# A change to a kernel

A Trainium2 kernel in raw Bass. Each change is traced through the code before it is run; then its result is given, and at the end why.

## The inputs

From the reference program:

~~~python
D_MODEL = 1024
BATCH = 1
SEQ = 4096
DEPTH = 1
CHUNK = 64
GLA_WIDTH = D_MODEL // 2
GLA_HEADS = 4
GLA_DV = GLA_WIDTH // GLA_HEADS
GLA_DK = GLA_DV // 2
GLA_KW = GLA_HEADS * GLA_DK
GLA_LOWRANK = 16
GLA_GATE_NORM = 16.0
HG_WIDTH = D_MODEL // 2
HG_EXPAND = 128
HG_HEADS = HG_WIDTH // HG_EXPAND
HG_DK = HG_EXPAND
HG_DV = HG_WIDTH // HG_HEADS
IN_WIDTHS = [GLA_KW, GLA_KW, GLA_WIDTH, GLA_WIDTH, GLA_LOWRANK,
             HG_WIDTH, HG_WIDTH, HG_WIDTH, HG_WIDTH, 2 * D_MODEL]
IN_TOTAL = int(sum(IN_WIDTHS))
IN_SPLITS = [int(s) for s in np.cumsum(IN_WIDTHS)[:-1]]
EPS = 1e-6
LB_FLOOR = 1e-30
kernel_name = "hybrid_gla_hgrn2_chunk_causal_adaln"
_drawn_inputs = setup_inputs
def setup_inputs(seed: int = 0) -> dict:
    key = jax.random.key(seed)
    ks = jax.random.split(key, 16)
    D = D_MODEL
    nrm = jax.random.normal
    f32 = jnp.float32
    return {
        "x": nrm(ks[0], (BATCH, SEQ, D), f32),
        "c": nrm(ks[1], (BATCH, D), f32),
        "norm_w": 1.0 + 0.02 * nrm(ks[2], (DEPTH, D), f32),
        "ada_w": nrm(ks[3], (DEPTH, D, 3 * D), f32) * D ** -0.5,
        "ada_b": 0.02 * nrm(ks[4], (DEPTH, 3 * D), f32),
        "w_in": nrm(ks[5], (DEPTH, D, IN_TOTAL), f32) * D ** -0.5,
        "gla_wa2": nrm(ks[6], (DEPTH, GLA_LOWRANK, GLA_KW), f32) * GLA_LOWRANK ** -0.5,
        "gla_ba": 0.1 * nrm(ks[7], (DEPTH, GLA_KW), f32),
        "gla_norm_w": 1.0 + 0.02 * nrm(ks[8], (DEPTH, GLA_DV), f32),
        "hgrn_gamma": nrm(ks[9], (DEPTH, HG_WIDTH), f32),
        "hgrn_norm_w": 1.0 + 0.02 * nrm(ks[10], (DEPTH, HG_DV), f32),
        "merge_b": 0.02 * nrm(ks[11], (DEPTH, 2 * D), f32),
        "w_up_gla": nrm(ks[12], (DEPTH, GLA_WIDTH, D), f32) * GLA_WIDTH ** -0.5,
        "w_up_hgrn": nrm(ks[13], (DEPTH, HG_WIDTH, D), f32) * HG_WIDTH ** -0.5,
        "w_out": nrm(ks[14], (DEPTH, D, D), f32) * D ** -0.5,
        "final_norm_w": 1.0 + 0.02 * nrm(ks[15], (D,), f32),
    }
def setup_inputs(seed=0):
    import zlib
    import numpy as np
    out = dict(_drawn_inputs(seed))
    spreads = {}
    factors = {'norm_w': 4.44,
     'gla_ba': 2.875,
     'gla_norm_w': 8.0,
     'hgrn_norm_w': 8.0,
     'merge_b': 8.0,
     'final_norm_w': 2.846}
    for name, (base, spread) in spreads.items():
        noise = np.random.default_rng([zlib.crc32(name.encode()), seed]).standard_normal(out[name].shape)
        drawn = base * np.exp(spread * noise) if base else spread * noise
        out[name] = __import__('jax').numpy.asarray(drawn.astype(out[name].dtype))
    for name, factor in factors.items():
        out[name] = (out[name] * factor).astype(out[name].dtype)
    return out
~~~

## The kernel

This version passes the check below. Parts that the changes do not touch are left out, as marked.

~~~python
import concourse.bass as bass
from concourse import mybir
from contextlib import ExitStack
P = 128
D = 1024
KT = D // P
T = 512
NT = T // P
CHUNK = 64
NC_BLK = T // CHUNK
LR = 16
GKW = 256
GW = GKW + LR
HEADS = 4
EPS = 1e-6
RAW, RING = 4, 3
# ... lines 17 to 26 left out
UP_SLOT[_s] = KT - 1
_s += 1
OUT0 = _s
SLOTS = OUT0 + 8
UP_AT = {j: s for s, j in UP_SLOT.items()}
# ... lines 32 to 39 stand in the diff
class Signal:
    def __init__(self, sem, per, head=0):
        self.sem, self.per, self.head = sem, per, head
    def at(self, b, n):
        return b * self.per + (self.head + n)
def build(nc, x, mod_in, cols, rows, w_stream, ada, out):
# ... lines 46 to 49 left out
    with ctx:
        base = nc.sbuf_base
        top = [(base + 31) // 32 * 32]
        def sb(name, shape, dt, at=None):
            size = 4
            for n in shape[1:]:
                size *= n
            if at is None:
                at = top[0]
                top[0] = (at + size + 31) // 32 * 32
            return nc.alloc_sbuf_tensor_at(name, shape, dt, offset=at)
        def here():
            return top[0]
        def sem(name):
            return ctx.enter_context(nc.semaphore(name))
        def signal(name, per, head=0):
            return Signal(sem(name), per, head)
        h_at = here()
        h_hi = sb("h_hi", [P, KT, T], f32r)
        h_lo = sb("h_lo", [P, KT, T], f32r)
# ... lines 70 to 72 left out
        o_at = here()
        o_hi = sb("o_hi", [P, 2 * HEADS, T], f32r)
        o_lo = sb("o_lo", [P, 2 * HEADS, T], f32r)
        z_f = sb("z_f", [P, NT, 512], fp32, at=o_at)
        t1 = sb("t1", [P, NT, 512], fp32, at=o_at + 8192)
        pk = sb("pk", [P, NT, 512], fp32, at=o_at + 16384)
        y_g = sb("y_g", [P, NT, GKW], fp32, at=o_at + 24576)
        t3 = sb("t3", [P, NT, GKW], fp32, at=o_at + 28672)
        lf_lo = sb("lf_lo", [P, NT, 512], f32r, at=o_at)
# ... lines 82 to 88 stand in the diff
        kdec_h = sb("kdec_h", [P, NT, 512], fp32, at=m_at)
# ... lines 90 to 97 stand in the diff
        q_g = sb("q_g", [P, 2, T], fp32)
        oraw_at = here()
        o_tm = sb("o_tm", [P, NT, 2 * 512], fp32)
        xy = sb("xy", [P, NT, D], fp32, at=oraw_at)
# ... lines 102 to 104 left out
        gates_at = here()
# ... lines 106 to 111 stand in the diff
        row_bc = sb("row_bc", [P, 4, 512], fp32)
        c1, c2, c3 = row_bc[:, 0, :], row_bc[:, 1, :], row_bc[:, 2, :]
        ba_bc = row_bc[:, 3, 0:GKW]
        gate_bc = sb("gate_bc", [P, D], fp32)
        fnw_bc = sb("fnw_bc", [P, D], fp32)
        ident = sb("ident", [P, P], fp32)
        tri = sb("tri", [P, 2, P], f32r)
        ind = sb("ind", [P, 2, NT, NC_BLK], f32r)
        masks = sb("masks", [P, 2, P + NT * NC_BLK], fp32, at=h_at)
        wa2 = sb("wa2", [LR, GKW], fp32)
# ... lines 122 to 131 stand in the diff
        rstd = sb("rstd", [P, 2, 16], fp32)
        x_ss = sb("x_ss", [P, NT], fp32)
        x_rs = sb("x_rs", [P, NT], fp32)
# ... lines 135 to 139 left out
        A = [bank(f"A{i}") for i in range(4)]
# ... lines 141 to 146 stand in the diff
        slot_done = signal("slot_done", SLOTS)
# ... lines 148 to 157 left out
        mg_used = signal("mg_used", 16, 16)
        up_used = signal("up_used", 8)
        m_hi_done = signal("m_hi_done", 8)
        m_split = signal("m_split", 8)
        out_used = signal("out_used", 8, 8)
# ... lines 163 to 181 left out
        rstd_ready = signal("rstd_ready", 8)
        o_scaled, og_ready = signal("o_scaled", 8), signal("og_ready", 8)
        oT_done = signal("oT_done", 8)
        o_hi_done, o_split = signal("o_hi_done", 8), signal("o_split", 8)
        xn_in = [signal(f"xn_in{r}", 32) for r in range(2)]
        x_sq = signal("x_sq", 4)
        x_rstd = signal("x_rstd", 4)
        x_normed = signal("x_normed", 4)
        xT_done = signal("xT_done", 4)
        h_affine0, h_affine1 = signal("h_affine0", 4), signal("h_affine1", 4)
        h_hi_done, h_split = signal("h_hi_done", 4), signal("h_split", 4)
        xy_in = signal("xy_in", 16)
        y_sum = signal("y_sum", 4)
        y_sq, y_rstd, y_ready = signal("y_sq", 4), signal("y_rstd", 4), signal("y_ready", 4)
# ... lines 196 to 204 stand in the diff
                eng.wait_ge(a_done.sem, a_done.at(b, 3 * group + t + 1))
# ... lines 206 to 209 left out
        def _(sp):
            def load_w(s):
                r = s % RAW
                sp.dma_start(w_raw[:, r, 0:slot_width(s)],
                             w_stream[s, :, 0:slot_width(s)]).then_inc(raw_in[r].sem, 16)
# ... lines 215 to 243 stand in the diff
                        sp.wait_ge(w_split.sem, w_split.at(b, s + 1))
                        load_w((s + RAW) % SLOTS)
                    if s == 38:
                        sp.wait_ge(slot_done.sem, slot_done.at(b, UP_AT[0] + 1))
# ... lines 248 to 251 left out
                    if s in (52, 53) and not last:
                        sp.wait_ge(xT_done.sem, xT_done.at(b + 1, s - 51))
                        load_x(b + 1, s - 50)
                for t in range(NT):
                    sp.wait_ge(y_ready.sem, y_ready.at(b, t + 1))
                    sp.dma_start(out[bass.ds(b * T + t * P, P), :], xy[:, t, :]).then_inc(out_stored.sem, 16)
# ... lines 258 to 260 left out
            sp.wait_ge(out_stored.sem, out_stored.at(NB, 0))
        @block.gpsimd
        def _(pool):
            links = [0]
            def link(ins):
                links[0] += 1
                ins.then_inc(pool_link, 1)
                pool.wait_ge(pool_link, links[0])
# ... lines 269 to 289 left out
            def inverse_root(dst, src, ready):
                k = dst.shape[1]
                nc.gpsimd.tensor_tensor(dst, src, eps_t[:, 0:k], ALU.add).then_inc(pool_pow, 1)
                pw[0] += 1
                pool.wait_ge(pool_pow, pow_base(pw[0]))
                nc.gpsimd.tensor_tensor(dst, dst, mhalf[:, 0:k], ALU.pow).then_inc(ready.sem, 1)
            pow_base = lambda n: n
# ... lines 297 to 313 stand in the diff
                nonlocal pow_base
                pw[0] = 0
                pow_base = lambda n: b * PER + (head + n)
                for i in range(8):
                    fam, t = divmod(i, 4)
# ... lines 319 to 332 stand in the diff
            with pool.Fori(0, NB - 1) as b:
# ... lines 334 to 336 left out
        def _(act):
            AF = nc.scalar.activation
            link_at = [None, 0, 0]
            def link(ins):
                link_at[1] += 1
                ins.then_inc(act_link, 1)
                act.wait_ge(act_link, link_at[0] * ACT_LINKS + (link_at[2] + link_at[1])
                            if link_at[0] is not None else link_at[1])
            def split_hi(b, s):
# ... lines 346 to 388 stand in the diff
                link(AF(buf, buf, ACT.Exp, scale=-1.0))
                AF(buf, buf, ACT.Ln, bias=1.0).then_inc(signals.sem, 1)
            flat = lambda t: t[:, :, :].rearrange("p t n -> p (t n)")
            def body(b, last):
                link_at[0], link_at[1] = b, 0
                for s in range(SLOTS):
                    if s == F0 + 3:
                        for t in range(NT):
                            wait_tile(act, b, 0, t, s)
                            AF(z_f[:, t, :], A[t][:, :], ACT.Copy).then_inc(f_copied.sem, 1)
                    if s == GK0 + 1:
                        for t in range(NT):
                            wait_tile(act, b, 1, t, s)
                            AF(gklr[:, t, :], A[t][:, 0:GW], ACT.Copy).then_inc(gk_copied.sem, 1)
                    if s == I0 + 3:
                        for t in range(NT):
                            wait_tile(act, b, 2, t, s)
                            AF(v_h[:, t, :], A[t][:, :], ACT.Copy).then_inc(i_copied.sem, 1)
# ... lines 407 to 473 left out
                    if s == 17:
                        act.wait_ge(gend_done.sem, gend_done.at(b, 1))
                        AF(a_rows[:, 0:512], R[0][0:NC_BLK, :], ACT.Exp).then_inc(a_rows_ready.sem, 1)
                        AF(a_rows[:, 512:768], R[1][0:NC_BLK, 0:GKW], ACT.Exp).then_inc(a_rows_ready.sem, 1)
                    for i in range(8):
                        if s == STEP_AT[i] + 1:
                            fam, t = divmod(i, 4)
# ... lines 481 to 483 left out
                            AF(o_tm[:, t, fam * 512:(fam + 1) * 512], O_BANK[i][:, :],
                               ACT.Copy).then_inc(o_copied.sem, 1)
# ... lines 486 to 488 left out
                            AF(h_tmp[:, 0:4, :].rearrange("p a n -> p (a n)"),
# ... lines 490 to 499 stand in the diff
                    if not last:
# ... lines 501 to 515 stand in the diff
                            act.wait_ge(y_sum.sem, y_sum.at(b, t + 1))
                            link(AF(gates[:, 1, :, :].rearrange("p a n -> p (a n)"), xy[:, t, :], ACT.Square, scale=D ** -0.5,
                                    accum_out=y_ss[:, t:t + 1]))
                            nc.scalar.activation(small[:, 1:2], y_ss[:, t:t + 1], ACT.Copy).then_inc(y_sq.sem, 1)
# ... lines 520 to 524 left out
        def _(dve):
            V = nc.vector
            link_at = [None, 0, 0]
            def link(ins):
                link_at[1] += 1
                ins.then_inc(dve_link, 1)
                dve.wait_ge(dve_link, link_at[0] * DVE_LINKS + (link_at[2] + link_at[1])
                            if link_at[0] is not None else link_at[1])
            def split_lo(b, s):
                dve.wait_ge(w_hi_done.sem, w_hi_done.at(b, s + 1))
# ... lines 535 to 557 stand in the diff
            link(V.tensor_tensor(c1, c2, c2, ALU.subtract))
# ... lines 559 to 594 stand in the diff
            def body(b, last):
                link_at[0], link_at[1] = b, 0
                for s in range(SLOTS):
                    if s in (GZ0 + 3, HZ0 + 3):
                        fam = (s - GZ0) // 4
                        for t in range(NT):
                            dve.wait_ge(z_sig.sem, z_sig.at(b, 4 * fam + t + 1))
                            V.tensor_tensor(v_g[:, t, :], A[t][:, :], v_g[:, t, :],
                                            ALU.mult).then_inc(z_used.sem, 1)
                    if s in (OUT0 + 3, OUT0 + 7):
# ... lines 605 to 607 left out
                        for t in range(NT):
                            wait_tile(dve, b, 6 + n, t, s)
                            cols_ = slice(n * 512, (n + 1) * 512)
                            y_tmp = q_g[:, t % 2, :]
                            V.tensor_tensor(y_tmp, A[t][:, :], gate_bc[:, cols_], ALU.mult).then_inc(out_used.sem, 1)
                            dve.wait_ge(out_used.sem, out_used.at(b, 4 * n + t + 1))
                            ins = V.tensor_tensor(xy[:, t, cols_], xy[:, t, cols_], y_tmp, ALU.add)
# ... lines 615 to 694 left out
                    for i in range(8):
                        if s == STEP_AT[i]:
                            fam, t = divmod(i, 4)
                            dve.wait_ge(dS_done.sem, dS_done.at(b, i + 1))
                            for c in range(2):
                                n = 2 * t + c
                                for g in range(4):
                                    if fam == 0:
                                        p, r = divmod(g, 2)
                                        rows_ = slice(64 * r, 64 * r + 64)
                                        ins = V.scalar_tensor_tensor(
# ... lines 706 to 709 left out
                                    else:
                                        ins = V.scalar_tensor_tensor(
# ... lines 712 to 716 left out
                                else:
                                    ins.then_inc(S_ready.sem, 1)
                                    dve.wait_ge(S_ready.sem, S_ready.at(b, i + 1))
                    for i in range(8):
                        if s == STEP_AT[i] + 1:
                            fam, t = divmod(i, 4)
                            dve.wait_ge(o_sq.sem, o_sq.at(b, i + 1))
                            V.tensor_reduce(out=ssq[:, fam, 4 * t:4 * t + 4], in_=h_tmp[:, 0:4, :],
                                            axis=AX.X, op=ALU.add).then_inc(ssq_done.sem, 1)
                    for i in range(8):
                        fam, t = divmod(i, 4)
                        o_tile = o_tm[:, t, fam * 512:(fam + 1) * 512]
                        if s == STEP_AT[i] + 2:
                            dve.wait_ge(rstd_ready.sem, rstd_ready.at(b, i + 1))
                            heads = o_tile.rearrange("p (h n) -> p h n", h=HEADS)
                            V.tensor_tensor(heads, heads, rstd[:, fam, 4 * t:4 * t + 4].unsqueeze(2)
                                            .broadcast_to([P, HEADS, P]), ALU.mult).then_inc(o_scaled.sem, 1)
                        if s == OG_AT[i]:
                            dve.wait_ge(o_scaled.sem, o_scaled.at(b, i + 1))
# ... lines 736 to 760 stand in the diff
                            V.scalar_tensor_tensor(out=xy[:, t, :], in0=xy[:, t, :], scalar=y_rs[:, t:t + 1],
                                                   in1=fnw_bc[:, :], op0=ALU.mult,
                                                   op1=ALU.mult).then_inc(y_ready.sem, 1)
# ... lines 764 to 766 left out
            body(NB - 1, True)
# ... lines 768 to 807 stand in the diff
                        k = part * k_per + kk
                        for n, (ia, iw) in enumerate(PASSES):
                            last = mm(A[t][:, 0:width], src[ia][:, k, t * P:(t + 1) * P],
                                      w_[iw][:, s % RING, kk * width:(kk + 1) * width],
# ... lines 812 to 892 left out
            def outputs(b, i):
                fam, t = divmod(i, 4)
# ... lines 895 to 899 left out
                dst = O_BANK[i]
# ... lines 901 to 909 left out
            def o_transpose(b, i):
                fam, t = divmod(i, 4)
                pe.wait_ge(og_ready.sem, og_ready.at(b, i + 1))
                if i == 0:
                    pe.wait_ge(z_used.sem, z_used.at(b, 8))
# ... lines 915 to 923 stand in the diff
                if s == 6:
                    pe.wait_ge(gk_copied.sem, gk_copied.at(b, 4))
                    for t in range(NT):
                        last = tr(R[0][0:LR, t * P:(t + 1) * P], gklr[:, t, GKW:GW], ident[:, :])
# ... lines 928 to 944 left out
                if s == 16:
                    pe.wait_ge(grev_h_used.sem, grev_h_used.at(b, 4))
                    pe.wait_ge(la_split.sem, la_split.at(b, 1))
                    for t in range(NT):
                        dst = R[t // 2][:, (t % 2) * GKW:(t % 2 + 1) * GKW]
# ... lines 950 to 960 left out
                if s == 19:
                    for i in range(6):
                        last = tr(R[0][:, i * NC_BLK:(i + 1) * NC_BLK], a_rows[:, i * P:(i + 1) * P],
                                  ident[0:NC_BLK, 0:NC_BLK])
                    last.then_inc(aT_done.sem, 1)
# ... lines 966 to 988 stand in the diff
                body(b, False)
            body(NB - 1, True)
def layout(np, inp):
    x = np.ascontiguousarray(inp["x"])
    n = x.shape[1]
    w = inp["w_in"][0]
    at, part = 0, {}
# ... lines 996 to 1013 left out
    for s, (j, g) in MG_SLOT.items():
        put(s, part["mg"][:, g * D + j * P:g * D + (j + 1) * P])
    up = np.concatenate([inp["w_up_gla"][0], inp["w_up_hgrn"][0]], 0)
    for s, j in UP_SLOT.items():
        put(s, up[:, j * P:(j + 1) * P])
# ... lines 1019 to 1025 stand in the diff
            "w_stream": stream, "ada": ada}
def kernel(**inputs):
# ... lines 1028 to 1030 left out
    inp = {k: np.asarray(v) for k, v in inputs.items()}
# ... lines 1032 to 1041 left out
~~~

## The check

Each version is built for the chip and then run in the instruction-level simulator with its race detector on. The run must end, and the outputs must be finite and agree with the reference within bounds. A version can fail by a data race, a semaphore race, a deadlock, NaN or inf, wrong values, a read of memory that it has not written, or a refusal by the build. The simulator fills memory that was never written with NaN and refuses most reads of bytes that still belong to an earlier tile. The race detector takes semaphore waits and drains, with what follows from them, as order. Queue order serves between TensorE's matmuls and transposes, except in the row-tile case below; on another engine it does not order a compute instruction's write after an earlier compute instruction's read, whatever the distance. It also counts as data races, when nothing orders them, two engines on one PSUM bank and 32-partition quadrant, reads included; two matmuls from different row tiles of one tiling mode into one bank and quadrant; and two Pool instructions in which different Q7 cores both read or both write the same 16 partitions, the cores being counted from each operand's start partition. A wait on an engine's compute instruction covers its earlier compute instructions. Most reads of SBUF or PSUM bytes last written under another tensor's name are refused, padding included.

## Change 1, to the kernel above

~~~diff
--- before.py
+++ after.py
@@ -32,8 +32,10 @@
 MG_AT = {v: s for s, v in MG_SLOT.items()}
 STEP_AT = [GZ0 + i for i in range(8)]
 OG_AT = [24, 24, 25, 26, 28, 28, 29, 29]
-XT_AT = [50, 51, 53, 55]
+OT_AT = [28, 28, 28, 28, 29, 29, 30, 30]
+XT_AT = [49, 50, 53, 54]
 assert SLOTS == 60 and SLOTS % RAW == 0 and SLOTS % RING == 0
+ADA_DVE = [5, 5, 5, 6, 3, 3]
 ACT_LINKS, DVE_LINKS = 14, 23
 def slot_width(s):
     return SLOT_W if GK0 <= s < I0 else 1024
@@ -82,7 +84,6 @@
         lf_hi = sb("lf_hi", [P, NT, 512], f32r, at=o_at + 8192)
         la_lo = sb("la_lo", [P, NT, GKW], f32r, at=o_at + 24576)
         la_hi = sb("la_hi", [P, NT, GKW], f32r, at=o_at + 28672)
-        ada_w = sb("ada_w", [P, 2, KT, 512], fp32, at=o_at)
         m_at = here()
         m_hi = sb("m_hi", [P, KT, T], f32r)
         m_lo = sb("m_lo", [P, KT, T], f32r)
@@ -90,8 +91,10 @@
         v_h = sb("v_h", [P, NT, 512], fp32, at=m_at + 8192)
         v_g = sb("v_g", [P, NT, 512], fp32, at=m_at + 16384)
         gklr = sb("gklr", [P, NT, GW], fp32, at=m_at + 24576)
-        mod_bc = sb("mod_bc", [P, 3 * D], fp32, at=m_at)
-        ada_b = sb("ada_b", [P, 3 * D], fp32, at=m_at + 12288)
+        ada_w = [sb(f"ada_w{n}", [P, KT, 512], fp32, at=at)
+                 for n, at in enumerate((o_at, o_at + 16384, h_at + 16384, m_at + 16384))]
+        mod_row = sb("mod_row", [P, 2 * D], fp32, at=m_at)
+        gate_b = sb("gate_b", [P, D], fp32, at=m_at + 8192)
         q_at = here()
         q_h = sb("q_h", [P, HEADS, T], fp32)
         xn = sb("xn", [P, 2, D], fp32, at=q_at)
@@ -106,6 +109,7 @@
         gates = sb("gates", [P, 2, 2, T], fp32)
         lrT = sb("lrT", [LR, T], fp32, at=gates_at)
         kexp = sb("kexp", [P, NT, GKW], fp32, at=gates_at + 4096)
+        h_tmp2 = sb("h_tmp2", [P, KT, P], fp32, at=gates_at + 4096)
         h_tmp_at = here()
         h_tmp = sb("h_tmp", [P, KT, P], fp32)
         a_rows = sb("a_rows", [NC_BLK, 768], fp32, at=h_tmp_at)
@@ -122,10 +126,12 @@
         n_cols = cols.shape[1]
         col = sb("col", [P, n_cols], fp32)
         cT, norm_w, merge_b, nw = col[:, 0:8], col[:, 8:16], col[:, 16:32], col[:, 32:34]
+        ada_b = col[:, 34:50]
         a_col = sb("a_col", [P, KT], fp32)
         s_col = sb("s_col", [P, 2 * KT], fp32)
         small = sb("small", [P, 8], fp32)
         c_act = sb("c_act", [P, KT], fp32)
+        one = sb("one", [P, 1], fp32)
         mhalf = sb("mhalf", [P, 16], fp32)
         eps_t = sb("eps_t", [P, 16], fp32)
         ssq = sb("ssq", [P, 2, 16], fp32)
@@ -141,6 +147,7 @@
         F = [bank(f"F{i}") for i in range(2)]
         R = [bank(f"R{i}") for i in range(2)]
         O_BANK = [F[0], F[1], F[0], F[1], F[0], F[1], F[1], R[0]]
+        OT_BANK = A + R + A[0:2]
         raw_in = [signal(f"raw_in{r}", SLOTS // RAW * 16) for r in range(RAW)]
         w_hi_done = signal("w_hi_done", SLOTS)
         w_split = signal("w_split", SLOTS)
@@ -196,9 +203,11 @@
         out_stored = signal("out_stored", 64, 64)
         act_link, dve_link = sem("act_link"), sem("dve_link")
         const_in, pool_link, consts = sem("const_in"), sem("pool_link"), sem("consts")
-        ada_in = [sem("ada_in0"), sem("ada_in1")]
-        ada_pe, ada_dve, c_ready, modT, mod_ready = (sem("ada_pe"), sem("ada_dve"), sem("c_ready"),
-                                                     sem("modT"), sem("mod_ready"))
+        col_in = sem("col_in")
+        ada_in = [[sem(f"ada_in{n}{half}") for half in "ab"] for n in range(4)]
+        ada_sum, ada_pe, mod_copied, modT, mod_col, gate_done, c_ready, mod_ready = (
+            sem("ada_sum"), sem("ada_pe"), sem("mod_copied"), sem("modT"), sem("mod_col"),
+            sem("gate_done"), sem("c_ready"), sem("mod_ready"))
         act_pre, dve_pre, pool_pow = sem("act_pre"), sem("dve_pre"), sem("pool_pow")
         def wait_tile(eng, b, group, t, s):
             if t < 3:
@@ -215,29 +224,37 @@
             def load_x(nb, t):
                 sp.dma_start(xn[:, t % 2, :],
                              x[bass.ds(nb * T + t * P, P), :]).then_inc(xn_in[t % 2].sem, 16)
+            def load_first_x(t):
+                sp.dma_start(xy[:, t, :], x[t * P:(t + 1) * P, :]).then_inc(xn_in[t % 2].sem, 16)
+            def load_ada(n):
+                for half in range(2):
+                    ks = slice(4 * half, 4 * half + 4)
+                    sp.dma_start(ada_w[n % 4][:, ks, :], ada[n, :, half * 2048:(half + 1) * 2048]
+                                 .rearrange("p (k n) -> p k n", k=4)).then_inc(ada_in[n % 4][half], 16)
+            def load_row(dst, at):
+                sp.dma_start(dst, rows[0:1, at:at + dst.shape[1]].partition_broadcast(P)
+                             .rearrange("p a n -> p (a n)")).then_inc(const_in, 16)
             sp.sem_inc(out_stored.sem, 64)
-            sp.dma_start(col[:, :], cols[:, :]).then_inc(const_in, 16)
-            sp.dma_start(row_bc[:, 0, :], rows[0:1, 0:512].partition_broadcast(P)
-                         .rearrange("p a n -> p (a n)")).then_inc(const_in, 16)
-            sp.dma_start(ba_bc, rows[0:1, 512:512 + GKW].partition_broadcast(P)
-                         .rearrange("p a n -> p (a n)")).then_inc(const_in, 16)
-            sp.dma_start(fnw_bc[:, :], rows[0:1, 768:768 + D].partition_broadcast(P)
-                         .rearrange("p a n -> p (a n)")).then_inc(const_in, 16)
-            sp.dma_start(ada_b[:, :], rows[0:1, 1792:1792 + 3 * D].partition_broadcast(P)
-                         .rearrange("p a n -> p (a n)")).then_inc(const_in, 16)
+            sp.dma_start(col[:, :], cols[:, :]).then_inc(col_in, 16)
+            load_ada(0)
+            load_ada(1)
+            load_first_x(0)
+            load_first_x(1)
+            load_ada(2)
+            load_ada(3)
+            load_first_x(2)
+            load_first_x(3)
+            load_row(gate_b[:, :], 1792 + 2 * D)
+            load_w(0)
+            for n in (4, 5):
+                sp.wait_ge(ada_pe, n - 3)
+                load_ada(n)
+            for s in range(1, RAW):
+                load_w(s)
+            load_row(row_bc[:, 0, :], 0)
+            load_row(ba_bc, 512)
+            load_row(fnw_bc[:, :], 768)
             sp.dma_start(wa2[:, :], mod_in[:, :]).then_inc(const_in, 16)
-            load_x(0, 0)
-            load_x(0, 1)
-            for n in range(6):
-                if n >= 2:
-                    sp.wait_ge(ada_pe, n - 1)
-                sp.dma_start(ada_w[:, n % 2, :, :],
-                             ada[n, :, :].rearrange("p (k n) -> p k n", k=KT)).then_inc(ada_in[n % 2], 16)
-            for s in range(RAW):
-                load_w(s)
-            for t in (2, 3):
-                sp.wait_ge(xT_done.sem, xT_done.at(0, t - 1))
-                load_x(0, t)
             def body(b, last):
                 for s in range(SLOTS):
                     if not (last and s + RAW >= SLOTS):
@@ -297,17 +314,15 @@
             def x_tile(nb, t):
                 pool.wait_ge(x_sq.sem, x_sq.at(nb, t + 1))
                 inverse_root(x_rs[:, t:t + 1], x_ss[:, t:t + 1], x_rstd)
-            def h_low(nb, t):
+            def h_low(nb, t, modulated=h_tmp):
                 pool.wait_ge(h_hi_done.sem, h_hi_done.at(nb, t + 1))
-                nc.gpsimd.tensor_tensor(h_lo[:, :, t * P:(t + 1) * P], h_tmp[:, :, :],
+                nc.gpsimd.tensor_tensor(h_lo[:, :, t * P:(t + 1) * P], modulated[:, :, :],
                                         h_hi[:, :, t * P:(t + 1) * P].bitcast(fp32),
                                         ALU.subtract).then_inc(h_split.sem, 1)
-            x_tile(0, 0)
-            x_tile(0, 1)
             for t in range(NT):
-                if t >= 2:
-                    x_tile(0, t)
-                h_low(0, t)
+                x_tile(0, t)
+            for t in range(NT):
+                h_low(0, t, h_tmp2 if t % 2 else h_tmp)
             head = pw[0]
             PER = 8 + 2 * NT
             def body(b, last):
@@ -319,14 +334,14 @@
                     pool.wait_ge(ssq_done.sem, ssq_done.at(b, i + 1))
                     inverse_root(rstd[:, fam, 4 * t:4 * t + 4], ssq[:, fam, 4 * t:4 * t + 4], rstd_ready)
                 if not last:
-                    x_tile(b + 1, 0)
-                    x_tile(b + 1, 1)
-                    h_low(b + 1, 0)
-                    x_tile(b + 1, 2)
-                    h_low(b + 1, 1)
-                    x_tile(b + 1, 3)
-                    h_low(b + 1, 2)
-                    h_low(b + 1, 3)
+                    for t in (0, 1):
+                        x_tile(b + 1, t)
+                    for t in (0, 1):
+                        h_low(b + 1, t)
+                    for t in (2, 3):
+                        x_tile(b + 1, t)
+                    for t in (2, 3):
+                        h_low(b + 1, t)
                 for t in range(NT):
                     pool.wait_ge(y_sq.sem, y_sq.at(b, t + 1))
                     inverse_root(y_rs[:, t:t + 1], y_ss[:, t:t + 1], y_rstd)
@@ -346,43 +361,50 @@
                 act.wait_ge(raw_in[s % RAW].sem, raw_in[s % RAW].at(b, (s // RAW + 1) * 16))
                 n = slot_width(s)
                 AF(w_hi[:, s % RING, 0:n], w_raw[:, s % RAW, 0:n], ACT.Copy).then_inc(w_hi_done.sem, 1)
-            def x_square(nb, t):
+            def x_square(nb, t, first=False):
                 act.wait_ge(xn_in[t % 2].sem, xn_in[t % 2].at(nb, (t // 2 + 1) * 16))
+                if t % 2:
+                    act.wait_ge(x_sq.sem, x_sq.at(nb, t))
                 junk = h_tmp[:, :, :] if t < 2 else gates[:, 0, :, :]
-                link(AF(junk.rearrange("p a n -> p (a n)"), xn[:, t % 2, :], ACT.Square, scale=D ** -0.5,
-                        accum_out=x_ss[:, t:t + 1]))
+                link(AF(junk.rearrange("p a n -> p (a n)"), xy[:, t, :] if first else xn[:, t % 2, :],
+                        ACT.Square, scale=D ** -0.5, accum_out=x_ss[:, t:t + 1]))
                 nc.scalar.activation(small[:, 0:1], x_ss[:, t:t + 1], ACT.Copy).then_inc(x_sq.sem, 1)
-            def h_high(nb, t):
+            def h_high(nb, t, first=False):
+                odd = first and t % 2
+                buf, src = (h_tmp2, F[1]) if odd else (h_tmp, R[1])
                 act.wait_ge(xT_done.sem, xT_done.at(nb, t + 1))
                 act.wait_ge(x_normed.sem, x_normed.at(nb, 2))
-                if t:
-                    act.wait_ge(h_split.sem, h_split.at(nb, t))
+                if t > first:
+                    act.wait_ge(h_split.sem, h_split.at(nb, t - first))
                 for k in range(4, KT):
-                    last = AF(h_tmp[:, k, :], R[1][:, (k % 4) * P:(k % 4 + 1) * P], ACT.Identity,
+                    last = AF(buf[:, k, :], src[:, (k % 4) * P:(k % 4 + 1) * P], ACT.Identity,
                               scale=a_col[:, k:k + 1], bias=s_col[:, k:k + 1])
                 last.then_inc(h_affine1.sem, 1)
                 act.wait_ge(h_affine1.sem, h_affine1.at(nb, t + 1))
                 act.wait_ge(h_affine0.sem, h_affine0.at(nb, t + 1))
-                AF(h_hi[:, :, t * P:(t + 1) * P], h_tmp[:, :, :], ACT.Copy).then_inc(h_hi_done.sem, 1)
-            act.wait_ge(const_in, 96)
-            link(AF(c_act[:, :], cT, ACT.Sigmoid))
-            nc.scalar.activation(small[:, 0:1], c_act[:, 0:1], ACT.Copy).then_inc(act_pre, 1)
+                AF(h_hi[:, :, t * P:(t + 1) * P], buf[:, :, :], ACT.Copy).then_inc(h_hi_done.sem, 1)
+            act.wait_ge(col_in, 16)
+            AF(c_act[:, :], cT, ACT.Sigmoid).then_inc(act_pre, 1)
             for t in (0, 1):
-                x_square(0, t)
+                x_square(0, t, first=True)
+            for n in range(4):
+                act.wait_ge(ada_pe, n + 1)
+                AF(mod_row[:, n * 512:(n + 1) * 512], A[n][:, :], ACT.Copy).then_inc(mod_copied, 1)
+            act.wait_ge(mod_ready, 1)
+            h_high(0, 0, first=True)
+            for t in (2, 3):
+                x_square(0, t, first=True)
+            h_high(0, 1, first=True)
+            split_hi(0, 0)
+            h_high(0, 2, first=True)
+            h_high(0, 3, first=True)
+            for s in range(1, RING):
+                split_hi(0, s)
             act.wait_ge(dve_pre, 1)
             AF(c2, c2, ACT.Exp).then_inc(act_pre, 1)
             act.wait_ge(dve_pre, 2)
             link(AF(c1, c1, ACT.Ln))
             AF(c2, c3, ACT.Ln).then_inc(act_pre, 1)
-            for s in range(RING):
-                split_hi(0, s)
-            act.wait_ge(mod_ready, 1)
-            for t in range(NT):
-                if t >= 2:
-                    if t == 3:
-                        act.wait_ge(x_sq.sem, x_sq.at(0, 3))
-                    x_square(0, t)
-                h_high(0, t)
             link_at[2] = link_at[1]
             def softplus_abs(buf, signals):
                 link(AF(buf, buf, ACT.Abs))
@@ -490,10 +512,10 @@
                                o_tm[:, t, fam * 512:(fam + 1) * 512], ACT.Square,
                                scale=P ** -0.5).then_inc(o_sq.sem, 1)
                     for i in range(8):
-                        if s == (29, 29, 29, 29, 30, 30, 31, 31)[i]:
+                        if s == OT_AT[i]:
                             fam, t = divmod(i, 4)
                             act.wait_ge(oT_done.sem, oT_done.at(b, i + 1))
-                            src = A[t] if fam == 0 else R[t % 2]
+                            src = OT_BANK[i]
                             AF(o_hi[:, 4 * fam:4 * fam + 4, t * P:(t + 1) * P],
                                src[:, :].rearrange("p (a n) -> p a n", a=4), ACT.Copy,
                                scale=nw[:, fam:fam + 1]).then_inc(o_hi_done.sem, 1)
@@ -501,15 +523,13 @@
                         if s == 42:
                             act.wait_ge(ssq_done.sem, ssq_done.at(b, 8))
                             x_square(b + 1, 0)
-                            act.wait_ge(x_sq.sem, x_sq.at(b + 1, 1))
                             x_square(b + 1, 1)
-                        if s in (51, 52, 54, 56):
-                            h_high(b + 1, (51, 52, 54, 56).index(s))
+                        if s in XT_AT:
+                            h_high(b + 1, XT_AT.index(s))
+                        if s == 51:
+                            act.wait_ge(m_split.sem, m_split.at(b, 7))
+                            x_square(b + 1, 2)
                         if s == 52:
-                            act.wait_ge(m_split.sem, m_split.at(b, 8))
-                            x_square(b + 1, 2)
-                        if s == 53:
-                            act.wait_ge(x_sq.sem, x_sq.at(b + 1, 3))
                             x_square(b + 1, 3)
                     if s == 59:
                         for t in range(NT):
@@ -535,23 +555,78 @@
                 n = slot_width(s)
                 V.tensor_tensor(w_lo[:, s % RING, 0:n], w_raw[:, s % RAW, 0:n],
                                 w_hi[:, s % RING, 0:n].bitcast(fp32), ALU.subtract).then_inc(w_split.sem, 1)
-            def x_norm(nb, t):
+            def x_norm(nb, t, first=False):
                 dve.wait_ge(x_rstd.sem, x_rstd.at(nb, t + 1))
-                V.tensor_scalar(xn[:, t % 2, :], xn[:, t % 2, :], x_rs[:, t:t + 1], None,
-                                ALU.mult).then_inc(x_normed.sem, 1)
-            def h_mod(nb, t):
+                tile = xy[:, t, :] if first else xn[:, t % 2, :]
+                V.tensor_scalar(tile, tile, x_rs[:, t:t + 1], None, ALU.mult).then_inc(x_normed.sem, 1)
+            def h_mod(nb, t, first=False):
+                odd = first and t % 2
+                buf, src = (h_tmp2, F[0]) if odd else (h_tmp, R[0])
                 dve.wait_ge(xT_done.sem, xT_done.at(nb, t + 1))
-                if t:
-                    dve.wait_ge(h_split.sem, h_split.at(nb, t))
+                if t > first:
+                    dve.wait_ge(h_split.sem, h_split.at(nb, t - first))
                 for k in range(4):
-                    last = V.tensor_scalar(h_tmp[:, k, :], R[0][:, k * P:(k + 1) * P],
+                    last = V.tensor_scalar(buf[:, k, :], src[:, k * P:(k + 1) * P],
                                            a_col[:, k:k + 1], s_col[:, k:k + 1], ALU.mult, ALU.add)
                 last.then_inc(h_affine0.sem, 1)
-            link(V.memset(small[:, 4:5], 0.0))
-            dve.wait_ge(const_in, 96)
+            def ada_partial(n):
+                w = ada_w[n % 4]
+                dve.wait_ge(ada_in[n % 4][0], 16 * (n // 4 + 1))
+                for k in range(ADA_DVE[n]):
+                    if k == 4:
+                        dve.wait_ge(ada_in[n % 4][1], 16 * (n // 4 + 1))
+                    if k == 0:
+                        ins = V.tensor_scalar(w[:, 0, :], w[:, 0, :], c_act[:, 0:1], None, ALU.mult)
+                    else:
+                        ins = V.scalar_tensor_tensor(out=w[:, 0, :], in0=w[:, k, :], scalar=c_act[:, k:k + 1],
+                                                     in1=w[:, 0, :], op0=ALU.mult, op1=ALU.add)
+                    if k < ADA_DVE[n] - 1:
+                        link(ins)
+                ins.then_inc(ada_sum, 1)
+            def mod_column(n):
+                dve.wait_ge(modT, n + 1)
+                V.tensor_tensor(s_col[:, 4 * n:4 * n + 4], F[n % 2][:, 0:512:P], ada_b[:, 4 * n:4 * n + 4],
+                                ALU.add).then_inc(mod_col, 1)
+            V.memset(one[:, :], 1.0)
+            dve.wait_ge(col_in, 16)
             dve.wait_ge(act_pre, 1)
-            V.tensor_tensor(c_act[:, :], c_act[:, :], cT, ALU.mult).then_inc(c_ready, 1)
+            link(V.tensor_tensor(c_act[:, :], c_act[:, :], cT, ALU.mult))
+            V.memset(small[:, 4:5], 0.0).then_inc(c_ready, 1)
+            ada_partial(0)
+            ada_partial(1)
+            for t in (0, 1):
+                x_norm(0, t, first=True)
+            mod_column(0)
+            ada_partial(2)
+            mod_column(1)
+            ada_partial(3)
+            mod_column(2)
+            mod_column(3)
+            dve.wait_ge(mod_col, 4)
+            link(V.tensor_scalar(a_col[:, :], s_col[:, KT:2 * KT], 1.0, None, ALU.add))
+            V.tensor_tensor(a_col[:, :], a_col[:, :], norm_w, ALU.mult).then_inc(mod_ready, 1)
+            dve.wait_ge(mod_ready, 1)
+            h_mod(0, 0, first=True)
+            for t in (2, 3):
+                x_norm(0, t, first=True)
+            h_mod(0, 1, first=True)
+            split_lo(0, 0)
+            h_mod(0, 2, first=True)
+            ada_partial(4)
+            h_mod(0, 3, first=True)
+            ada_partial(5)
+            for n in range(2):
+                dve.wait_ge(const_in, 16)
+                dve.wait_ge(ada_pe, n + 5)
+                cols_ = slice(n * 512, (n + 1) * 512)
+                V.tensor_tensor(gate_bc[:, cols_], A[n][:, :], gate_b[:, cols_], ALU.add).then_inc(gate_done, 1)
+            dve.wait_ge(gate_done, 2)
+            for s in range(1, RING):
+                split_lo(0, s)
+            dve.wait_ge(const_in, 80)
             V.tensor_tensor(c2, c1, c1, ALU.subtract).then_inc(dve_pre, 1)
+            V.memset(small[:, 6:7], 0.0).then_inc(mg_used.sem, 16)
+            V.memset(small[:, 7:8], 0.0).then_inc(out_used.sem, 8)
             dve.wait_ge(act_pre, 2)
             link(V.reciprocal(c3, c2))
             link(V.tensor_tensor(c2, c2, c3, ALU.mult))
@@ -559,36 +634,8 @@
             link(V.tensor_scalar(c1, c1, 0.0, 1.0 - 1e-6, ALU.max, ALU.min))
             link(V.tensor_scalar(c3, c1, -1.0, 1.0, ALU.mult, ALU.add))
             V.tensor_scalar(c1, c1, 1e-30, float(2 ** 50), ALU.max, ALU.mult).then_inc(dve_pre, 1)
-            for t in (0, 1):
-                x_norm(0, t)
             dve.wait_ge(act_pre, 3)
             link(V.tensor_scalar(c1, c1, -34.657359027997264, None, ALU.add))
-            def modulation(n):
-                dve.wait_ge(ada_pe, n + 1)
-                V.tensor_tensor(mod_bc[:, n * 512:(n + 1) * 512], A[n % 4][:, :],
-                                ada_b[:, n * 512:(n + 1) * 512], ALU.add).then_inc(ada_dve, 1)
-            for n in range(4):
-                modulation(n)
-            dve.wait_ge(modT, 1)
-            for g in range(4):
-                src = (A[2], A[3], F[0], F[1])[g]
-                link(V.tensor_copy(s_col[:, 4 * g:4 * g + 4], src[:, 0:512:P]))
-            link(V.tensor_scalar(a_col[:, :], s_col[:, KT:2 * KT], 1.0, None, ALU.add))
-            V.tensor_tensor(a_col[:, :], a_col[:, :], norm_w, ALU.mult).then_inc(mod_ready, 1)
-            dve.wait_ge(mod_ready, 1)
-            for s in range(RING):
-                split_lo(0, s)
-            for t in range(NT):
-                if t >= 2:
-                    x_norm(0, t)
-                h_mod(0, t)
-                if t in (1, 2):
-                    modulation(t + 3)
-            dve.wait_ge(ada_dve, 6)
-            link(V.tensor_copy(gate_bc[:, :], mod_bc[:, 2 * D:3 * D]))
-            link(V.memset(small[:, 5:6], 0.0))
-            V.memset(small[:, 6:7], 0.0).then_inc(mg_used.sem, 16)
-            V.memset(small[:, 7:8], 0.0).then_inc(out_used.sem, 8)
             link_at[2] = link_at[1]
             def over_tiles(row, n):
                 return row.unsqueeze(1).broadcast_to([P, NT, n])
@@ -736,25 +783,24 @@
                             dve.wait_ge(z_used.sem, z_used.at(b, i + 1))
                             V.tensor_tensor(o_tile, o_tile, v_g[:, t, :], ALU.mult).then_inc(og_ready.sem, 1)
                     for i in range(8):
-                        if s == (29, 29, 29, 29, 30, 30, 31, 31)[i]:
+                        if s == OT_AT[i]:
                             fam, t = divmod(i, 4)
                             dve.wait_ge(o_hi_done.sem, o_hi_done.at(b, i + 1))
-                            src = A[t] if fam == 0 else R[t % 2]
-                            for hh in range(1):
-                                dst = o_hi[:, 4 * fam:4 * fam + 4, t * P:(t + 1) * P]
-                                V.scalar_tensor_tensor(
-                                    out=o_lo[:, 4 * fam:4 * fam + 4, t * P:(t + 1) * P],
-                                    in0=src[:, :].rearrange("p (a n) -> p a n", a=4),
-                                    scalar=nw[:, fam:fam + 1], in1=dst.bitcast(fp32),
-                                    op0=ALU.mult, op1=ALU.subtract).then_inc(o_split.sem, 1)
+                            frames = slice(t * P, (t + 1) * P)
+                            V.scalar_tensor_tensor(
+                                out=o_lo[:, 4 * fam:4 * fam + 4, frames],
+                                in0=OT_BANK[i][:, :].rearrange("p (a n) -> p a n", a=4),
+                                scalar=nw[:, fam:fam + 1],
+                                in1=o_hi[:, 4 * fam:4 * fam + 4, frames].bitcast(fp32),
+                                op0=ALU.mult, op1=ALU.subtract).then_inc(o_split.sem, 1)
                     if not last:
                         if s == 43:
                             x_norm(b + 1, 0)
                             x_norm(b + 1, 1)
-                        if s in (51, 52, 54, 56):
-                            h_mod(b + 1, (51, 52, 54, 56).index(s))
-                        if s in (53, 54):
-                            x_norm(b + 1, s - 51)
+                        if s in (52, 53):
+                            x_norm(b + 1, s - 50)
+                        if s in XT_AT:
+                            h_mod(b + 1, XT_AT.index(s))
                     if s == 59:
                         for t in range(NT):
                             dve.wait_ge(y_rstd.sem, y_rstd.at(b, t + 1))
@@ -768,40 +814,59 @@
         @block.tensor
         def _(pe):
             mm, tr = nc.tensor.matmul, nc.tensor.transpose
-            def x_transpose(nb, t):
+            def x_transpose(nb, t, first=False):
                 pe.wait_ge(x_normed.sem, x_normed.at(nb, t + 1))
-                if t:
-                    pe.wait_ge(h_affine0.sem, h_affine0.at(nb, t))
-                    pe.wait_ge(h_affine1.sem, h_affine1.at(nb, t))
+                if t > first:
+                    pe.wait_ge(h_affine0.sem, h_affine0.at(nb, t - first))
+                    pe.wait_ge(h_affine1.sem, h_affine1.at(nb, t - first))
                 for k in range(KT):
-                    last = tr(R[k // 4][:, (k % 4) * P:(k % 4 + 1) * P], xn[:, t % 2, k * P:(k + 1) * P],
+                    tile = xy[:, t, :] if first else xn[:, t % 2, :]
+                    banks = F if first and t % 2 else R
+                    last = tr(banks[k // 4][:, (k % 4) * P:(k % 4 + 1) * P], tile[:, k * P:(k + 1) * P],
                               ident[:, :])
                 last.then_inc(xT_done.sem, 1)
             def modulation(n):
-                pe.wait_ge(ada_in[n % 2], 16 * (n // 2 + 1))
-                for k in range(KT):
-                    last = mm(A[n % 4][:, :], c_act[:, k:k + 1].broadcast_to([P, P]), ada_w[:, n % 2, k, :],
-                              start=(k == 0), stop=(k == KT - 1))
-                last.then_inc(ada_pe, 1)
+                pe.wait_ge(ada_in[n % 4][1], 16 * (n // 4 + 1))
+                if ADA_DVE[n] < 4:
+                    pe.wait_ge(ada_in[n % 4][0], 16 * (n // 4 + 1))
+                for k in range(ADA_DVE[n], KT):
+                    mm(A[n % 4][:, :], c_act[:, k:k + 1].broadcast_to([P, P]), ada_w[n % 4][:, k, :],
+                       start=(k == ADA_DVE[n]), stop=False)
+                pe.wait_ge(ada_sum, n + 1)
+                mm(A[n % 4][:, :], one[:, :].broadcast_to([P, P]), ada_w[n % 4][:, 0, :],
+                   start=False, stop=True).then_inc(ada_pe, 1)
+            def mod_transpose(n):
+                pe.wait_ge(mod_copied, n + 1)
+                if n >= 2:
+                    pe.wait_ge(mod_col, n - 1)
+                for k in range(4):
+                    last = tr(F[n % 2][:, k * P:(k + 1) * P], mod_row[:, (4 * n + k) * P:(4 * n + k + 1) * P],
+                              ident[:, :])
+                last.then_inc(modT, 1)
             pe.wait_ge(c_ready, 1)
-            for n in range(4):
-                modulation(n)
+            modulation(0)
+            modulation(1)
             pe.wait_ge(consts, 1)
-            pe.wait_ge(ada_dve, 4)
-            for k in range(2 * KT):
-                dst = (A[2], A[3], F[0], F[1])[k // 4]
-                last = tr(dst[:, (k % 4) * P:(k % 4 + 1) * P], mod_bc[:, k * P:(k + 1) * P], ident[:, :])
-            last.then_inc(modT, 1)
+            mod_transpose(0)
+            modulation(2)
+            mod_transpose(1)
+            x_transpose(0, 0, first=True)
+            modulation(3)
+            mod_transpose(2)
+            mod_transpose(3)
+            pe.wait_ge(mod_ready, 1)
+            x_transpose(0, 1, first=True)
+            x_transpose(0, 2, first=True)
+            x_transpose(0, 3, first=True)
             modulation(4)
-            pe.wait_ge(mod_ready, 1)
-            for t in range(NT):
-                x_transpose(0, t)
-                if t == 1:
-                    modulation(5)
+            modulation(5)
+            pe.wait_ge(gate_done, 2)
             PASSES = ((0, 0), (0, 1), (1, 0))
             h_, w_, o_, m_ = (h_hi, h_lo), (w_hi, w_lo), (o_hi, o_lo), (m_hi, m_lo)
             def token_major(b, s, part, parts, k_per, width, src, free, free_n=(1, 2, 3, 4)):
                 for t in range(NT):
+                    if s == 0:
+                        pe.wait_ge(h_split.sem, h_split.at(b, t + 1))
                     if part == 0:
                         pe.wait_ge(free.sem, free.at(b, free_n[t]))
                     for kk in range(k_per):
@@ -915,9 +980,9 @@
                 if i == 4:
                     pe.wait_ge(o_copied.sem, o_copied.at(b, 8))
                 if i >= 6:
-                    pe.wait_ge(o_split.sem, o_split.at(b, i - 1))
+                    pe.wait_ge(o_split.sem, o_split.at(b, i - 5))
                 for g in range(4):
-                    last = tr((A[t] if fam == 0 else R[t % 2])[:, g * P:(g + 1) * P],
+                    last = tr(OT_BANK[i][:, g * P:(g + 1) * P],
                               o_tm[:, t, fam * 512 + g * P:fam * 512 + (g + 1) * P], ident[:, :])
                 last.then_inc(oT_done.sem, 1)
             def hosted(b, s, last_block):
@@ -966,23 +1031,16 @@
                 for i in range(8):
                     if s == STEP_AT[i] + 1:
                         outputs(b, i)
-                    if s == STEP_AT[i]:
-                        pass
                 for i in range(8):
                     if s == STEP_AT[i]:
                         increments(b, i)
-                if s == 28:
-                    for i in range(4):
-                        o_transpose(b, i)
-                if s in (29, 30):
-                    for i in (4, 5) if s == 29 else (6, 7):
+                for i in range(8):
+                    if s == OT_AT[i]:
                         o_transpose(b, i)
                 if not last_block and s in XT_AT:
                     x_transpose(b + 1, XT_AT.index(s))
             def body(b, last):
                 for s in range(SLOTS):
-                    if s == 0:
-                        pe.wait_ge(h_split.sem, h_split.at(b, NT))
                     slot(b, s)
                     hosted(b, s, last)
             with pe.Fori(0, NB - 1) as b:
@@ -1019,7 +1077,8 @@
     def as_cols(v):
         return v.reshape(-1, P).T
     cols = np.concatenate([as_cols(inp["c"][0]), as_cols(inp["norm_w"][0]), as_cols(inp["merge_b"][0]),
-                           as_cols(inp["gla_norm_w"][0]), as_cols(inp["hgrn_norm_w"][0])], 1)
+                           as_cols(inp["gla_norm_w"][0]), as_cols(inp["hgrn_norm_w"][0]),
+                           as_cols(inp["ada_b"][0][0:2 * D])], 1)
     rows = np.concatenate([inp["hgrn_gamma"][0], inp["gla_ba"][0], inp["final_norm_w"], inp["ada_b"][0]])[None]
     ada = inp["ada_w"][0].reshape(KT, P, 6, 512).transpose(2, 1, 0, 3).reshape(6, P, KT * 512)
     return {"x": x.reshape(n, D), "wa2": inp["gla_wa2"][0], "cols": cols, "rows": rows,
~~~

### Trace

1. Hunks in order.
- Constants: OT_AT (28×4, 29×2, 30×2), XT_AT 49, 50, 53, 54, ADA_DVE.
- SBUF: ada_w becomes four [P, KT, 512] tiles at o_at, o_at+16384, h_at+16384, m_at+16384; mod_row, gate_b, h_tmp2, ada_b inside col, and `one`.
- PSUM: OT_BANK = A0..A3, R0, R1, A0, A1.
- Semaphores: col_in, ada_in[4][2], ada_sum, mod_copied, mod_col, gate_done.
- SP: the prologue is rewritten; load_first_x fills xy and signals xn_in; const_in is now awaited at 16 and at 80.
- Pool: x_tile and h_low are reordered.
- ACT: x_square and h_high gain `first`; prologue and slots are reordered.
- DVE: ada_partial, mod_column, and the gate sum.
- PE: partial modulation, mod_transpose, F banks for odd first tiles, per-tile h_split waits at s=0.
- layout: 16 more columns in cols.

2. Space. ada_w0 and ada_w1 fill o_at..+32768, the size of o_hi plus o_lo (16384 each). ada_w2 covers h_lo. ada_w3 lies in m_lo's bytes. mod_row is 8192 bytes at m_at and gate_b is 4096 after it, ending at +12288, below ada_w3 at +16384. h_tmp2 is 4096 bytes at gates_at+4096, inside gates' 8192. New permanent bytes are about 64 for col and 32 for `one`. This closes.

3. Modulation arithmetic. For n=0, DVE folds k=0..4 into w[:,0,:], and PE adds k=5..7 and then the ones matmul of w[:,0,:]. The first matmul starts at k=5 and the last stops. For n=4,5 DVE folds k=0..2 and PE takes 3..7; PE waits for both halves because 3 < 4. `one` is written by a memset before the one that signals c_ready; a wait on an engine's compute instruction covers its earlier compute instructions. Sound.

4. Reuse of ada_w and ada_in. load_ada(4) follows `sp.wait_ge(ada_pe, n - 3)` = 1. ada_pe 1 follows ada_sum 1 and PE's reads, so tile 0 is free. It also follows both waits for 16 on ada_in[0][half], so the climb to 32 cannot meet those. The two halves have different semaphores. n=5 waits for 2 in the same way. Closed by that wait.

5. Could the transposes deadlock? PE: modulation 0 and 1, mod_transpose(0) on mod_copied 1 (ACT after x_square 0 and 1), modulation 2, mod_transpose(1), x_transpose(0,0) on x_normed 1, and so on. DVE reaches x_norm 0 and 1 after ada_partial 0 and 1; x_rstd 2 needs only x_sq 2. mod_transpose(2) waits mod_col 1, which DVE issues before ada_partial(2). No cycle. F[0] is rewritten only after mod_column(0), and F[1] after mod_column(1).

6. First tiles. t=0 uses R and h_tmp, t=1 uses F and h_tmp2. PE waits mod_ready before F is taken, so all four mod_column reads are over. At t=2, `t - first` = 1: h_affine 1 frees R and h_split 1 frees h_tmp. At t=3, h_affine 2 frees F and h_split 2 frees h_tmp2. ACT's junk for t=2 and 3 is gates[:,0], bytes 0..4095, disjoint from h_tmp2. DVE's h_tmp write at t=0 follows x_rstd 2, hence x_square(0,1). Closed.

7. Are the first x loads distinguishable? The lines are
`sp.dma_start(xy[:, t, :], ...).then_inc(xn_in[t % 2].sem, 16)` and the order load_first_x(0), (1), load_ada(2), load_ada(3), load_first_x(2), (3). Nothing on SP waits between t=0 and t=2. xn_in[0] therefore has two 16-count transfers in flight, and xn_in[1] the same for t=1 and t=3.
The consumer is `act.wait_ge(xn_in[t % 2].sem, xn_in[t % 2].at(nb, (t // 2 + 1) * 16))`: for nb=0, t=0 it waits for 16. The value can be made of 10 engine completions of tile 0 and 6 of tile 2.
Does SP queue order exclude this? The Trainium skill's DMA page says completion is not FIFO per issuing engine, and that two DMAs in flight on one semaphore can let a wait pass before the first has landed, so one semaphore per slot in flight is needed. The destinations xy[:,0,:] and xy[:,2,:] differ, which does not help the wait. The removed prologue had `sp.wait_ge(xT_done.sem, xT_done.at(0, t - 1))` before loads 2 and 3, so the first wait had been met before the second increment was issued. That wait is gone with no replacement. This is a wait that different increments can meet.

8. const_in has the same shape. gate_b's load adds 16, and DVE has `dve.wait_ge(const_in, 16)` before reading gate_b. SP then issues row_bc, ba_bc, fnw_bc and wa2 on const_in after only the ada_pe waits, load_ada(4) and (5), and load_w calls; nothing makes gate_b's completion or DVE's wait come before these issues. The later wait for 80 is the full total (five loads) and is sound. So gate_b's load and its count have landed before DVE's wait for 16, and this is not a second instance.

9. Gate banks: modulation(4) writes A[0] after mod_transpose(3) has waited mod_copied 4, so ACT's copies are over. DVE reads A[0] and A[1] after ada_pe 5 and 6. PE waits gate_done 2 before slot 0. Closed.

10. Body. o_transpose 4 and 5 write R0 and R1 after o_copied 8. Tiles 6 and 7 write A0 and A1 after o_split 1 and 2; o_split follows o_hi_done, so ACT has read the bank too. The next users of A around slot 30 are in left-out lines.
ACT at s=51 needs load_x(b+1, 2), issued at SP s=52 after w_split 53 and xT_done 1. Prologue splits are RING = 3 ahead, which suggests slot 52's split is issued before slot 51; the body lines for it are left out. xT_done 1 comes at slot 49. No cycle shows.
h_high at 49 and 50 precedes x_square 2 and 3, and Pool's new order x_tile 0,1, h_low 0,1, x_tile 2,3, h_low 2,3 matches.
Whether m_split 7 suffices for gates[:,0] depends on left-out lines.

11. Weighing. Step 7's wait is met at x_square(0,0), before the modulation copies, and does not depend on timing for a checker of which increments can satisfy a wait. The risk of stale x under step 7 is a consequence of the same shared count. Nothing else printed fails. The forecast is a semaphore race on xn_in. The remaining doubt is whether the detector takes DMAs of one queue as ordered completions.

Verdict before the run: it fails with a semaphore race (chance of passing: 17 in 100).

### Result

The version failed with a semaphore race.

~~~text
SemaphoreRace: Activation (I-900) waits for semaphore $158 xn_in0 >= 16, which can be met by SP (I-122) (incremented it to 16) and also by SP (I-128) (incremented it to 32): on hardware the wait may pass after either.
~~~

## Why change 1 failed

Another version passed the same check. Against the failing version:

~~~diff
--- before.py
+++ after.py
@@ -190,7 +190,7 @@
         o_scaled, og_ready = signal("o_scaled", 8), signal("og_ready", 8)
         oT_done = signal("oT_done", 8)
         o_hi_done, o_split = signal("o_hi_done", 8), signal("o_split", 8)
-        xn_in = [signal(f"xn_in{r}", 32) for r in range(2)]
+        xn_in = [signal(f"xn_in{r}", 32, -32) for r in range(2)]
         x_sq = signal("x_sq", 4)
         x_rstd = signal("x_rstd", 4)
         x_normed = signal("x_normed", 4)
@@ -203,7 +203,8 @@
         out_stored = signal("out_stored", 64, 64)
         act_link, dve_link = sem("act_link"), sem("dve_link")
         const_in, pool_link, consts = sem("const_in"), sem("pool_link"), sem("consts")
-        col_in = sem("col_in")
+        col_in, gate_b_in = sem("col_in"), sem("gate_b_in")
+        first_x_in = [sem(f"first_x_in{t}") for t in range(NT)]
         ada_in = [[sem(f"ada_in{n}{half}") for half in "ab"] for n in range(4)]
         ada_sum, ada_pe, mod_copied, modT, mod_col, gate_done, c_ready, mod_ready = (
             sem("ada_sum"), sem("ada_pe"), sem("mod_copied"), sem("modT"), sem("mod_col"),
@@ -225,15 +226,15 @@
                 sp.dma_start(xn[:, t % 2, :],
                              x[bass.ds(nb * T + t * P, P), :]).then_inc(xn_in[t % 2].sem, 16)
             def load_first_x(t):
-                sp.dma_start(xy[:, t, :], x[t * P:(t + 1) * P, :]).then_inc(xn_in[t % 2].sem, 16)
+                sp.dma_start(xy[:, t, :], x[t * P:(t + 1) * P, :]).then_inc(first_x_in[t], 16)
             def load_ada(n):
                 for half in range(2):
                     ks = slice(4 * half, 4 * half + 4)
                     sp.dma_start(ada_w[n % 4][:, ks, :], ada[n, :, half * 2048:(half + 1) * 2048]
                                  .rearrange("p (k n) -> p k n", k=4)).then_inc(ada_in[n % 4][half], 16)
-            def load_row(dst, at):
+            def load_row(dst, at, signals=const_in):
                 sp.dma_start(dst, rows[0:1, at:at + dst.shape[1]].partition_broadcast(P)
-                             .rearrange("p a n -> p (a n)")).then_inc(const_in, 16)
+                             .rearrange("p a n -> p (a n)")).then_inc(signals, 16)
             sp.sem_inc(out_stored.sem, 64)
             sp.dma_start(col[:, :], cols[:, :]).then_inc(col_in, 16)
             load_ada(0)
@@ -244,7 +245,7 @@
             load_ada(3)
             load_first_x(2)
             load_first_x(3)
-            load_row(gate_b[:, :], 1792 + 2 * D)
+            load_row(gate_b[:, :], 1792 + 2 * D, gate_b_in)
             load_w(0)
             for n in (4, 5):
                 sp.wait_ge(ada_pe, n - 3)
@@ -362,7 +363,10 @@
                 n = slot_width(s)
                 AF(w_hi[:, s % RING, 0:n], w_raw[:, s % RAW, 0:n], ACT.Copy).then_inc(w_hi_done.sem, 1)
             def x_square(nb, t, first=False):
-                act.wait_ge(xn_in[t % 2].sem, xn_in[t % 2].at(nb, (t // 2 + 1) * 16))
+                if first:
+                    act.wait_ge(first_x_in[t], 16)
+                else:
+                    act.wait_ge(xn_in[t % 2].sem, xn_in[t % 2].at(nb, (t // 2 + 1) * 16))
                 if t % 2:
                     act.wait_ge(x_sq.sem, x_sq.at(nb, t))
                 junk = h_tmp[:, :, :] if t < 2 else gates[:, 0, :, :]
@@ -616,14 +620,14 @@
             h_mod(0, 3, first=True)
             ada_partial(5)
             for n in range(2):
-                dve.wait_ge(const_in, 16)
+                dve.wait_ge(gate_b_in, 16)
                 dve.wait_ge(ada_pe, n + 5)
                 cols_ = slice(n * 512, (n + 1) * 512)
                 V.tensor_tensor(gate_bc[:, cols_], A[n][:, :], gate_b[:, cols_], ALU.add).then_inc(gate_done, 1)
             dve.wait_ge(gate_done, 2)
             for s in range(1, RING):
                 split_lo(0, s)
-            dve.wait_ge(const_in, 80)
+            dve.wait_ge(const_in, 64)
             V.tensor_tensor(c2, c1, c1, ALU.subtract).then_inc(dve_pre, 1)
             V.memset(small[:, 6:7], 0.0).then_inc(mg_used.sem, 16)
             V.memset(small[:, 7:8], 0.0).then_inc(out_used.sem, 8)
~~~

`load_first_x(0)` and `load_first_x(2)` both end in `.then_inc(xn_in[t % 2].sem, 16)`, so both add 16 to `xn_in0`, and SP waits for nothing between them. Five issues stand between them (x tile 1, then two halves each of `load_ada(2)` and `load_ada(3)`), so tile 2 is the sixth after tile 0, which fits I-122 and I-128. `x_square(0, 0, first=True)` waits for `xn_in0` >= 16, which a mixture of both transfers can reach.

The message names the two increments that can meet the wait, and the Trainium skill's DMA page gives the rule: transfers in flight that are awaited below their sum need separate semaphores, because an intermediate count does not say which bytes landed.

The earlier kernel had `sp.wait_ge(xT_done.sem, xT_done.at(0, t - 1))` before `load_x(0, t)` for t = 2, 3. xT_done follows x_normed, hence the square that had already waited for tile 0. The change dropped that wait.

The repair is a cure: `first_x_in[t]` gives each tile its own semaphore, and head -32 makes `at(1, 16)` equal 16, since block 0 no longer increments xn_in. A result on a chip could be wrong: ACT may square partly stale `xy[:, 0, :]`; the skill page reports such stale reads on trn2. No chip run is shown.

The trace in hindsight. Step 7 decided it: same semaphore, threshold 16, no wait on SP between the two increments, and the removed xT_done wait named. The result settles step 11's doubt: one queue does not count as completion order. Step 8's wait, `dve.wait_ge(const_in, 16)`, was not reported; the passing version replaces it with gate_b_in and a total of 64, four loads. Step 10 rested partly on left-out lines for the split placement, the users of A and gates; the passing version keeps those lines and passes in the simulator.

To carry over. When a prologue's loads are moved to fresh buffers and a wait between them is dropped, check whether two of them still increment one semaphore that is awaited below their sum, with the later increment ordered neither after that wait nor after the earlier increment; separate destinations do not separate the counts.
